# A change to a kernel

A Trainium2 kernel in Tile. Each change is traced through the code before it is run; then its result is given, and at the end why.

## The inputs

From the reference program:

~~~python
D_MODEL = 2048
BATCH = 1
SEQ = 256
DEPTH = 2
HEAD_DIM = 128
GRID_W = 64
NA_HEADS = 8
NA_WIDTH = NA_HEADS * HEAD_DIM
NA_WIN_R = 8
NA_WIN_C = 16
WA_HEADS = 8
WA_KV_HEADS = 2
WA_WIDTH = WA_HEADS * HEAD_DIM
WA_KV_WIDTH = WA_KV_HEADS * HEAD_DIM
WA_WINDOW = 128
WA_BLOCK = 128
MIX_WIDTH = NA_WIDTH + WA_WIDTH
PROJ_SPLITS = (NA_WIDTH, NA_WIDTH, NA_WIDTH, WA_WIDTH, WA_KV_WIDTH, WA_KV_WIDTH)
PROJ_WIDTH = sum(PROJ_SPLITS)
D_FF = 5632
CONV_W = 3
ROPE_THETA = 10000.0
EPS = 1e-6
NEG = -1e30
kernel_name = "hybrid_na_swa_convffn_encoder"
_drawn_inputs = setup_inputs
def setup_inputs(seed: int = 0) -> dict:
    key = jax.random.key(seed)
    ks = jax.random.split(key, 20)
    f32 = jnp.float32
    nrm = lambda k, shp, sc: jax.random.normal(k, shp, f32) * sc
    centre = jnp.zeros((CONV_W, 1), f32).at[CONV_W // 2].set(1.0)
    return {
        "x": nrm(ks[0], (BATCH, SEQ, D_MODEL), 1.0),
        "positions": jnp.arange(SEQ, dtype=jnp.int32),
        "ln1_g": 1.0 + nrm(ks[1], (DEPTH, D_MODEL), 0.02),
        "w_in": nrm(ks[2], (DEPTH, D_MODEL, PROJ_WIDTH), D_MODEL ** -0.5),
        "qn_a": 1.0 + nrm(ks[3], (DEPTH, HEAD_DIM), 0.02),
        "kn_a": 1.0 + nrm(ks[4], (DEPTH, HEAD_DIM), 0.02),
        "rpb": nrm(ks[5], (DEPTH, NA_HEADS, 2 * NA_WIN_R - 1, 2 * NA_WIN_C - 1), 0.1),
        "qn_b": 1.0 + nrm(ks[6], (DEPTH, HEAD_DIM), 0.02),
        "kn_b": 1.0 + nrm(ks[7], (DEPTH, HEAD_DIM), 0.02),
        "sink": nrm(ks[8], (DEPTH, WA_HEADS), 0.5),
        "on_a": 1.0 + nrm(ks[9], (DEPTH, NA_WIDTH), 0.02),
        "on_b": 1.0 + nrm(ks[10], (DEPTH, WA_WIDTH), 0.02),
        "w_out": nrm(ks[11], (DEPTH, MIX_WIDTH, D_MODEL), 0.5 * MIX_WIDTH ** -0.5),
        "ln2_g": 1.0 + nrm(ks[12], (DEPTH, D_MODEL), 0.02),
        "w_up": nrm(ks[13], (DEPTH, D_MODEL, 2 * D_FF), D_MODEL ** -0.5),
        "conv_w": centre[None] + nrm(ks[14], (DEPTH, CONV_W, 2 * D_FF), 0.3),
        "conv_b": nrm(ks[15], (DEPTH, 2 * D_FF), 0.01),
        "w_down": nrm(ks[16], (DEPTH, D_FF, D_MODEL), 0.5 * D_FF ** -0.5),
    }
def setup_inputs(seed=0):
    import zlib
    import numpy as np
    out = dict(_drawn_inputs(seed))
    spreads = {}
    factors = {'ln1_g': 2.709,
     'qn_a': 8.0,
     'kn_a': 8.0,
     'qn_b': 7.474,
     'kn_b': 7.626,
     'sink': 8.0,
     'on_a': 5.636,
     'on_b': 5.418,
     'ln2_g': 4.459,
     'conv_b': 8.0}
    for name, (base, spread) in spreads.items():
        noise = np.random.default_rng([zlib.crc32(name.encode()), seed]).standard_normal(out[name].shape)
        drawn = base * np.exp(spread * noise) if base else spread * noise
        out[name] = __import__('jax').numpy.asarray(drawn.astype(out[name].dtype))
    for name, factor in factors.items():
        out[name] = (out[name] * factor).astype(out[name].dtype)
    return out
~~~

## The kernel

This version passes the check below. Parts that the changes do not touch are left out, as marked.

~~~python
import math
from contextlib import ExitStack
import numpy as np
import concourse.bass as bass
import concourse.tile as tile
from concourse import mybir
from concourse._compat import with_exitstack
from concourse.masks import make_identity
F32 = mybir.dt.float32
F32R = mybir.dt.float32r
I32 = mybir.dt.int32
AF = mybir.ActivationFunctionType
ALU = mybir.AluOpType
AX = mybir.AxisListType
P = 128
L = 2
T = 256
TT = T // P
D = 2048
KD = D // P
HD = 128
NH = 8
GRID_W = 64
WIN_R = 8
WIN_C = 16
WINDOW = 128
FF = 5632
NF = FF // P
FG = 4
PART = 8
CHUNKS = (8, 8, 8, 8, 8, 4)
MIDS = 17
NB = 4
EPS = 1e-6
NEG = -1e30
JOBS = ("va0", "kvb", "qb0", "qb1", "ka0", "qa0", "qa1", "ka1", "va1")
NJ = len(JOBS)
KW = T // 2 + WIN_C // 2 * (T // GRID_W)
SCALE = 1.0 / math.sqrt(HD)
LOAD_AHEAD = 3
SPLIT_AHEAD = 4
AHEAD_PRIO = 40
SHIFT = 48
UP_AT = 56
WARM = 14
@with_exitstack
def encoder_kernel(
    ctx: ExitStack,
    tc: tile.TileContext,
    a: dict,
    out: bass.AP,
):
    nc = tc.nc
    const = ctx.enter_context(tc.tile_pool(name="const", bufs=1))
    wp = ctx.enter_context(tc.tile_pool(name="wp", bufs=2))
    act = ctx.enter_context(tc.tile_pool(name="act", bufs=1))
    work = ctx.enter_context(tc.tile_pool(name="work", bufs=2))
    psum = ctx.enter_context(tc.tile_pool(name="psum", bufs=4, space=bass.MemoryType.PSUM))
    def load_const(name, shape, src, dt=F32):
        t = const.tile(shape, dt, name=name)
        nc.sync.dma_start(out=t, in_=src)
        return t
    x = const.tile([P, TT, D], F32, name="x")
    const.tile([P, SHIFT], F32, name="shift")
    head = const.tile([P, 2 * L * KD + 2 * T], F32, name="head")
    ln_g = head[:, 0:2 * L * KD].rearrange("p (w l k) -> p w l k", w=2, l=L)
    ident = const.tile([P, P], F32, name="ident")
    make_identity(nc, ident)
    ones = const.tile([P, P], F32, name="ones")
    nc.vector.memset(ones, 1.0)
    power = const.tile([P, TT * 4], F32, name="power")
    nc.vector.memset(power, -0.5)
    halfpi = const.tile([P, 1], F32, name="halfpi")
    nc.vector.memset(halfpi, math.pi / 2)
    def mm(ps, lhsT, rhs, start, stop):
        nc.tensor.matmul(ps, lhsT, rhs, start=start, stop=stop, skip_group_check=True)
    def rsqrt(ps, inv_n, dst, tag):
        v = work.tile(list(dst.shape), F32, name="v_" + tag, bufs=1)
        nc.vector.tensor_scalar(v, ps, inv_n, EPS, op0=ALU.mult, op1=ALU.add)
        e = power[:, 0:math.prod(dst.shape[1:])]
        if len(dst.shape) == 3:
            e = e.rearrange("p (t h) -> p t h", t=TT)
        nc.gpsimd.tensor_tensor(dst, v, e, op=ALU.pow)
    def split(hi, lo, src, scale=None):
        if scale is None:
            high = nc.scalar.activation(hi, src, AF.Copy)
            nc.vector.tensor_sub(lo, src, hi.bitcast(F32))
        else:
            high = nc.scalar.activation(hi, src, AF.Copy, scale=scale)
            nc.vector.scalar_tensor_tensor(lo, src, scale, hi.bitcast(F32),
                                           op0=ALU.mult, op1=ALU.subtract)
        return high
    def add_square(acc, src, first):
        sq = acc if first else work.tile([P, T], F32, name="sq", bufs=2)
        nc.scalar.activation(sq, src, AF.Square)
        if not first:
            nc.gpsimd.tensor_add(acc, acc, sq)
    xs = {}
    st = {}
    def prep_x(l, which, k, src):
        xs[k] = act.tile([P, 2, T], F32R, name=f"xs{k}")
        split(xs[k][:, 0], xs[k][:, 1], src, ln_g[:, which, l, k:k + 1])
    def square_x(nb):
        if nb == 0:
            st["ss"] = act.tile([P, TT, NB], F32, name="ss_x")
        for tt in range(TT):
            sq = work.tile([P, TT, T], F32, name="prob", bufs=2)
            nc.scalar.activation(sq.rearrange("p t n -> p (t n)"), x[:, tt, nb * 512:(nb + 1) * 512], AF.Square,
                                 accum_out=st["ss"][:, tt, nb:nb + 1])
    def turn_x(l, which, nb):
        for k in range(4 * nb, 4 * nb + 4, 2):
            ps = psum.tile([P, 2, T], F32, name="S", bufs=2)
            for j in range(2):
                for tt in range(TT):
                    nc.tensor.transpose(ps[:, j, tt * P:(tt + 1) * P], x[:, tt, (k + j) * P:(k + j + 1) * P], ident)
            for j in range(2):
                prep_x(l, which, k + j, ps[:, j, :])
    def stat_x(which):
        v = work.tile([P, TT], F32, name="ssum", bufs=2)
        nc.vector.reduce_sum(v, st["ss"], axis=AX.X)
        st["r1"] = act.tile([P, TT], F32, name="r1")
        rsqrt(v, 1.0 / D, st["r1"], "c2")
        if which == 1:
            d = work.tile([P, 4, HD], F32, name="tq", bufs=2)
            for tt in range(TT):
                nc.vector.tensor_scalar(d[:, tt], ident, st["r1"][:, tt:tt + 1], None, op0=ALU.mult)
            ps = psum.tile([P, T], F32, name="pv", bufs=1)
            mm(ps, ones, d[:, 0:TT].rearrange("p t d -> p (t d)"), True, True)
            st["r2"] = act.tile([P, T], F32, name="acc_b")
            nc.scalar.activation(st["r2"], ps, AF.Copy)
    def stat_o(grp):
        ps = psum.tile([P, TT], F32, name="pv", bufs=1)
        for tt in range(TT):
            mm(ps[:, tt:tt + 1], acc_o[grp][:, tt * P:(tt + 1) * P], ones[:, 0:1], True, True)
        st["ro"] = act.tile([P, TT], F32, name="ro", bufs=2)
        rsqrt(ps, 1.0 / (NH * HD), st["ro"], "c2")
    rope = {}
    def rope_base():
        W = [P, TT, HD // 2]
        posf = const.tile([P, TT], F32, name="posf")
        nc.vector.tensor_copy(posf, par["pos"])
        tmp = work.tile([P, 4, HD], F32, name="tq", bufs=2)
        r, k1, k2, r1 = (tmp[:, i].rearrange("p (t d) -> p t d", t=TT) for i in range(4))
        for tt in range(TT):
# ... lines 145 to 149 left out
        for _ in range(8):
# ... lines 151 to 155 left out
        def nearest(dst, src, unit):
            magic = 1.5 * 2.0 ** 23 * unit
            nc.vector.tensor_scalar(dst, src, i2p, magic, op0=ALU.mult, op1=ALU.add)
            nc.vector.tensor_scalar(dst, dst, magic, None, op0=ALU.subtract)
        def less(dst, k, c):
            nc.vector.scalar_tensor_tensor(dst, k, -c, dst, op0=ALU.mult, op1=ALU.add)
# ... lines 162 to 177 left out
        sin = const.tile(W, F32, name="sin")
        cos = const.tile(W, F32, name="cos")
# ... lines 180 to 183 left out
    def load_qk_g(l):
        par["qk_g"] = act.tile([P, 4, HD], F32, name="qk_g")
        nc.sync.dma_start(out=par["qk_g"], in_=a["qk_g"][l].partition_broadcast(P))
    def rope_tables(l):
        h = HD // 2
        for n, w, s in (("q", 2, SCALE), ("k", 3, 1.0)):
            ta = act.tile([P, TT, HD], F32, name=f"ta_{n}")
            tb = act.tile([P, TT, HD], F32, name=f"tb_{n}")
# ... lines 192 to 197 left out
        gq = act.tile([P, HD], F32, name="gq")
        nc.vector.tensor_scalar(gq, par["qk_g"][:, 0], SCALE, None, op0=ALU.mult)
        rope["ga"] = gq, par["qk_g"][:, 1]
    qT, kT, V, acc_o = {}, {}, {}, {}
    os = {}
    def evac_v(ps, cols, key):
        n = len(range(*cols.indices(512)))
        if key[0] == "b":
            V[key] = act.tile([P, 2, TT, n], F32R, name="v_b", bufs=1)
            for tt in range(TT):
                split(V[key][:, 0, tt], V[key][:, 1, tt], ps[:, tt, cols], st["r1"][:, tt:tt + 1])
            return
        v = act.tile([P, TT, n], F32, name="v_a", bufs=1)
        for tt in range(TT):
            nc.scalar.activation(v[:, tt, :], ps[:, tt, cols], AF.Copy, scale=st["r1"][:, tt:tt + 1])
        V[key] = v
    def evac_qk(ps, nh, kind):
# ... lines 215 to 217 left out
        ss = work.tile([P, TT, 4], F32, name="ss", bufs=2)
        for tt in range(TT):
            q = work.tile([P, 4, HD], F32, name="qtok", bufs=3)[:, :nh, :]
            nc.scalar.activation(q, ps[:, tt, :n].rearrange("p (h d) -> p h d", h=nh), AF.Copy,
                                 scale=st["r1"][:, tt:tt + 1])
            sq = work.tile([P, 4, HD], F32, name="tq", bufs=2)[:, :nh, :]
# ... lines 224 to 226 left out
        if nh < 4:
            ssv = work.tile([P, TT, nh], F32, name="ssk", bufs=1)
            nc.vector.tensor_copy(ssv, ss[:, :, :nh])
            ss = ssv
        r = work.tile([P, TT, nh], F32, name=f"r_qk{nh}", bufs=2)
        rsqrt(ss, 1.0 / HD, r, f"qk{nh}")
        for tt in range(TT):
# ... lines 234 to 238 left out
            else:
                ta, tb = rope["q" if isq else "k"]
                h = HD // 2
                t = work.tile([P, 4, HD], F32, name="tq", bufs=2)[:, :nh, :]
# ... lines 243 to 247 left out
    def transpose_qk(qn, nh, store, base, bufs, tag, two_parts):
        for p in range(0, nh, 2):
            ps = psum.tile([P, 2, T], F32, name="tr", bufs=1)
# ... lines 251 to 253 left out
            if two_parts:
                t = [act.tile([P, 2, T], F32R, name=n, bufs=k) for n, k in ((tag, bufs), ("mid", MIDS))]
# ... lines 256 to 258 left out
            else:
                t = act.tile([P, 2, T], F32, name=tag, bufs=bufs)
# ... lines 261 to 264 left out
    def load_bias(l, h):
        b = work.tile([P, TT, KW], F32, name="bias", bufs=2)
        nc.sync.dma_start(out=b, in_=a["bias"][l, h])
        sm["bias", h] = b
    def thrice(ps, w, mv, first, last):
        for i, (p, m) in enumerate(((0, 0), (1, 0), (0, 1))):
            mm(ps, w[p], mv[m], first and i == 0, last and i == 2)
    def scores(l, grp, h):
        q = qT[grp, h]
        k = kT[grp, h if grp == "a" else h // 4]
        ps = psum.tile([P, TT, T], F32, name="S", bufs=2)
# ... lines 276 to 280 left out
        else:
            p = work.tile([P, TT, T], F32, name="prob", bufs=2)
# ... lines 283 to 286 left out
        for tt in range(TT):
# ... lines 288 to 291 left out
        nm = work.tile([P, TT], F32, name="nm", bufs=3)
        rs = work.tile([P, TT], F32, name="rs", bufs=3)
        for tt in range(TT):
            nc.vector.tensor_tensor_reduce(p[:, tt, keys[tt]], ps[:, tt, 0:n], b[:, tt, :], -1.0, init,
                                           ALU.add, ALU.min, nm[:, tt:tt + 1])
        for tt in range(TT):
            nc.scalar.activation(p[:, tt, keys[tt]], p[:, tt, keys[tt]], AF.Exp, scale=-1.0,
                                 bias=nm[:, tt:tt + 1], accum_out=rs[:, tt:tt + 1])
        if grp == "b":
            es = work.tile([P, TT], F32, name="es", bufs=2)
# ... lines 302 to 304 left out
        for tt in range(TT):
            nc.vector.tensor_scalar(p[:, tt, keys[tt]], p[:, tt, keys[tt]], rs[:, tt:tt + 1], None, op0=ALU.mult)
        sm[grp, h] = p
    def transpose_p(grp, h):
        p = sm.pop((grp, h))
        ps = psum.tile([P, TT, T], F32, name="tr", bufs=1)
# ... lines 311 to 313 left out
        if grp == "a":
            t = work.tile([P, TT, T], F32, name="pT", bufs=4)
# ... lines 316 to 318 left out
        else:
            t = [work.tile([P, TT, T], F32R, name="pT", bufs=4) for _ in range(2)]
            split(*t, ps)
        sm["T", grp, h] = t
    def values(l, grp, h):
        t = sm.pop(("T", grp, h))
        ps = psum.tile([P, T], F32, name="pv", bufs=1)
# ... lines 326 to 334 left out
        if h == 0:
            acc_o[grp] = act.tile([P, T], F32, name=f"acc_{grp}")
        k = g * NH + h
        os[k] = act.tile([P, 2, T], F32R, name="mid", bufs=MIDS)
        split(os[k][:, 0], os[k][:, 1], ps, par["on_g"][:, l, g, h:h + 1])
        add_square(acc_o[grp], ps, h == 0)
    quanta = []
    side = {}
    def at(q, f, *args, half=1):
        side.setdefault((q, half), []).append((f, args))
    def two(ps, w_h, w_l, mv, first, last):
        mm(ps, w_h, mv, first, False)
        mm(ps[:, 1], w_l, mv[:, 0], False, last)
    def three(ps, terms, hv, lv, first, last, apart=False):
        n = len(terms)
        order = [(x_part, w, tt) for x_part, w in ((0, hv), (1, hv), (0, lv)) for tt in range(TT)]
        if apart:
            order.sort(key=lambda o: o[2])
        for x_part, w, tt in order:
            for i, x2 in enumerate(terms):
                mm(ps[:, tt], x2[:, x_part, tt * P:(tt + 1) * P], w[:, i],
                   first and w is hv and x_part == 0 and i == 0, last and w is lv and i == n - 1)
    cur = {}
    def banks(key, first):
        if first:
            cur[key] = psum.tile([P, TT, 512], F32, name="mm", bufs=2)
        return cur[key]
    def q_win(l, j, u):
        def body(q, half, hi, lo):
            ps = banks("in", u == 0 and half == 0)
            hv, lv = (w.rearrange("p (k n) -> p k n", k=2) for w in (hi, lo))
            k = 4 * u + 2 * half
            three(ps, (xs[k], xs[k + 1]), hv, lv, k == 0, k == KD - 2)
            if half == 0:
                return
            if u == 0 and j == 0 and l > 0:
                load_qk_g(l)
            if u == 2 and j == 1:
                rope_tables(l)
            if u == 3:
                if l == 0 and j == 0:
                    at(q + 4, done_win, q, l, j, ps, half=0)
                else:
                    done_win(q, l, j, ps)
        return body
    def done_win(q, l, j, ps):
# ... lines 381 to 388 left out
        else:
# ... lines 390 to 394 left out
            if name in ("qb0", "qb1", "qa0", "ka1"):
                for i in range(4):
# ... lines 397 to 402 left out
                    at(s + (4 if grp == "a" else 3), values, l, grp, h)
    def add_x(nb, ps, r=None):
        xv = x[:, :, nb * 512:(nb + 1) * 512]
        if r is None and not isinstance(ps, _Both):
            nc.vector.tensor_add(xv, xv, ps)
        elif r is None:
            for tt in range(TT):
                nc.vector.tensor_add(xv[:, tt], xv[:, tt], ps[:, tt])
        else:
            for tt in range(TT):
                nc.vector.scalar_tensor_tensor(xv[:, tt], ps[:, tt], r[:, tt:tt + 1], xv[:, tt],
                                               op0=ALU.mult, op1=ALU.add)
    def q_wout(l, grp, nb, u):
        def body(q, half, hi, lo):
            g = 0 if grp == "a" else 1
            ps = banks("out", u == 0 and half == 0)
            hv, lv = (w.rearrange("p (k n) -> p k n", k=2) for w in (hi, lo))
            h = 4 * u + 2 * half
            three(ps, (os[g * NH + h], os[g * NH + h + 1]), hv, lv, h == 0, h == NH - 2)
            if nb == 0 and u == 0 and half == 1:
                stat_o(grp)
            if u == 1 and half == 1:
                if grp == "b":
                    add_x(nb, ps, st["ro"])
                else:
                    whole_x(q, l, 1, nb, ps, st["ro"])
        return body
    def whole_x(q, l, which, nb, ps, r=None, after=(1, 0)):
        with tc.high_priority(offset=4 * AHEAD_PRIO if nb == NB - 1 else 0):
            add_x(nb, ps, r)
        at(q + after[0], square_x, nb, half=after[1])
        at(q + after[0], turn_x, l, which, nb, half=after[1])
        if nb == NB - 1:
            at(q + 1, stat_x, which)
    gs = {}
    def q_up(l, f, u):
        def body(q, half, hi, lo):
            if u == 0 and half == 0:
                cur["up"] = psum.tile([P, 2, 2, T], F32, name="mm", bufs=2)
            ps = cur["up"]
            hv, lv = (w.rearrange("p (k j n) -> p k j n", k=4, j=2) for w in (hi, lo))
            for j in range(2):
                for kk in range(4):
                    k = 8 * u + 4 * half + kk
                    two(ps[:, j], hv[:, kk, j], lv[:, kk, j], xs[k], k == 0, k == KD - 1)
            if u == 1 and half == 1:
                with tc.high_priority(offset=4 * AHEAD_PRIO if f == NF - 1 else 0):
                    glu(l, f, ps)
        return body
    def glu(l, f, ps):
        ux = halo[f % 2]
        r = T // GRID_W
        t = work.tile([P, 2, T], F32, name="prob", bufs=2)
        nc.scalar.activation(t, ps[:, :, 0], AF.Copy)
        nc.vector.tensor_add(t, t, ps[:, :, 1])
        st["u"] = nc.vector.tensor_mul(ux[:, :, r:r + T], t, st["r2"][:, None, :].to_broadcast([P, 2, T]))
        nc.gpsimd.tensor_copy(ux[:, :, 1:r], ux[:, :, T:T + r - 1])
        nc.gpsimd.tensor_copy(ux[:, :, T + r:T + 2 * r - 1], ux[:, :, r + 1:2 * r])
        y = work.tile([P, 2, T], F32, name="pT", bufs=4)
        for j in range(2):
            c = j * NF + f
            w0, w1, w2, b = (par["conv"][:, l, i, c:c + 1] for i in range(4))
            nc.scalar.activation(y[:, j, :], ux[:, j, r:r + T], AF.Identity, scale=w1, bias=b)
            for w, o in ((w0, 0), (w2, 2 * r)):
                nc.vector.scalar_tensor_tensor(y[:, j, :], ux[:, j, o:o + T], w, y[:, j, :],
                                               op0=ALU.mult, op1=ALU.add)
        nc.scalar.activation(t[:, 0, :], y[:, 0, :], AF.Silu)
        m = work.tile([P, T], F32, name="bias", bufs=2)
        nc.vector.tensor_mul(m, t[:, 0, :], y[:, 1, :])
        gs[f] = act.tile([P, 2, T], F32R, name="mid", bufs=MIDS)
        split(gs[f][:, 0], gs[f][:, 1], m)
        ms[f] = m
        if f % 2 and f < NF // PART * PART:
            sums_mid(f // 2, ms.pop(f - 1), ms.pop(f))
    ms, ss = {}, {}
    def sums_mid(p, m1, m2):
        a, b = slice(0, P), slice(P, T)
        v = work.tile([P, 4, HD], F32, name="tq", bufs=2)
        nc.vector.tensor_add(v[:, 0], m1[:, b], m2[:, b])
        nc.vector.tensor_sub(v[:, 1], v[:, 0], m1[:, a])
        nc.vector.tensor_sub(v[:, 2], m1[:, a], m1[:, b])
        nc.vector.tensor_sub(v[:, 3], m2[:, a], v[:, 1])
        for i in range(2):
            t = act.tile([P, 2, T], F32R, name="mid", bufs=MIDS)
            split(t[:, 0], t[:, 1], v[:, 2 * i:2 * i + 2].rearrange("p j n -> p (j n)"))
            for j in range(2):
                ss[p, 2 * i + j] = t[:, :, j * P:(j + 1) * P]
    def q_seven(l, c, i):
        f = sum(CHUNKS[:c]) + 2 * i
        p = f // 2
        a, b = slice(0, P), slice(P, T)
        def body(q, part, hi, lo):
            if i == 0 and part == 0:
                t = psum.tile([P, 2, 512], F32, name="mm", bufs=2)
                ps = {1: t[:, 0], 6: t[:, 1]}
                for n, name, k in ((5, "S", 2), (7, "S", 2), (3, "tr", 1), (4, "pv", 1)):
                    ps[n] = psum.tile([P, 512], F32, name=name, bufs=k)
                cur["seven"] = ps
            ps = cur["seven"]
            hv, lv = (w.rearrange("p (k n) -> p k n", k=2) for w in (hi, lo))
            todo = (((3, ss[p, 3]), (1, gs[f][:, :, a])),
                    ((7, ss[p, 2]), (5, ss[p, 0])),
                    ((4, gs[f + 1][:, :, b]), (6, ss[p, 1])))[part]
            for j, (n, x2) in enumerate(todo):
                for x_part, w in ((0, hv), (1, hv), (0, lv)):
                    mm(ps[n], x2[:, x_part], w[:, j], i == 0 and x_part == 0 and w is hv,
                       i == PART // 2 - 1 and w is lv)
            if i == PART // 2 - 1 and part == 2:
                with tc.high_priority(offset=AHEAD_PRIO):
                    add_seven(ps)
        return body
    def add_seven(ps):
        t = work.tile([P, 4, HD], F32, name="tq", bufs=2).rearrange("p a d -> p (a d)")
        x11, x12 = x[:, 0, 0:512], x[:, 0, 512:1024]
        x21, x_2, x2_ = x[:, 1, 0:512], x[:, :, 512:1024], x[:, 1, 0:1024].rearrange("p (j n) -> p j n", j=2)
        both = lambda v: v[:, None, :].to_broadcast([P, 2, 512])
        nc.vector.tensor_add(x11, x11, ps[1])
        nc.scalar.activation(t, ps[1], AF.Copy)
        nc.vector.tensor_add(t, t, ps[6])
        nc.vector.tensor_add(x12, x12, t)
        nc.vector.tensor_add(x12, x12, ps[3])
        nc.vector.tensor_add(x_2, x_2, both(ps[5]))
        nc.vector.tensor_add(t, t, ps[7])
        nc.vector.tensor_add(x2_, x2_, both(t))
        nc.vector.tensor_sub(x21, x21, ps[4])
    def q_plain(l, c):
        f0 = sum(CHUNKS[:c])
        def body(q, half, hi, lo):
            if half == 0:
                cur["dn"] = psum.tile([P, TT, 512], F32, name="mm", bufs=2)
            ps = cur["dn"][:, 0]
            hv, lv = (w.rearrange("p (k n) -> p k n", k=2) for w in (hi, lo))
            for x_part, w in ((0, hv), (1, hv), (0, lv)):
                for i in range(2):
                    mm(ps, gs[f0 + 4 * half + 2 * i + 1][:, x_part, 0:P], w[:, i],
                       half == 0 and i == 0 and x_part == 0 and w is hv, half == 1 and i == 1 and w is lv)
            if half == 1:
                xv = x[:, 0, 0:512]
                nc.vector.tensor_add(xv, xv, ps)
        return body
    def q_down(l, c, nb, g):
        f0, nf = sum(CHUNKS[:c]), CHUNKS[c]
        def body(q, half, hi, lo):
            names = {2: ("tr", "pv"), 3: ("S", "S") if l == L - 1 else ()}.get(nb, ())
            if nf < PART and names:
                if half == 0:
                    cur["end", nb] = _Both(*(psum.tile([P, 512], F32, name=n, bufs=names.count(n)) for n in names))
                ps = cur["end", nb]
            else:
                ps = cur["dn"] if nf == PART else banks(("dn", nb), g == 0 and half == 0)
            hv, lv = (w.rearrange("p (k n) -> p k n", k=2) for w in (hi, lo))
            i = FG * g + 2 * half
            three(ps, (gs[f0 + i], gs[f0 + i + 1]), hv, lv, i == 0, i == nf - 2,
                  l == L - 1 and c == len(CHUNKS) - 1 and i == nf - 2)
            if g < nf // FG - 1 or half == 0:
                return
            if c < len(CHUNKS) - 1:
                add_x(nb, ps)
            elif l + 1 < L:
                whole_x(q, l + 1, 0, nb, ps, after=((2, 1), (2, 0), (1, 1), (1, 1))[nb])
            else:
                n = 2 if nb == NB - 1 else 1
                for tt in range(TT):
                    xv = x[:, tt, nb * 512:(nb + 1) * 512]
                    nc.vector.tensor_add(xv, xv, ps[:, tt])
                    for i in range(n):
                        m = slice(nb * 512 + i * 512 // n, nb * 512 + (i + 1) * 512 // n)
                        (nc.sync, nc.scalar)[i].dma_start(out=out[:, tt, m], in_=x[:, tt, m])
        return body
    ends = []
    for l in range(L):
        for j in range(NJ):
            for u in range(4):
                quanta.append((a["w_in"][l, j, u], q_win(l, j, u), ""))
        for grp in "ba":
            for nb in range(NB):
                for u in range(2):
                    quanta.append((a["w_out"][l, 0 if grp == "a" else 1, nb, u], q_wout(l, grp, nb, u), ""))
        f = 0
        for c, nf in enumerate(CHUNKS):
            end = min(sum(CHUNKS[:c + 1]) + 1, NF)
            while f < end:
                for u in range(2):
                    quanta.append((a["w_up"][l, f, u], q_up(l, f, u), "up"))
                f += 1
            down = lambda nb, g: (a["w_down"][l, sum(CHUNKS[:c]) // FG + g, nb], q_down(l, c, nb, g), "")
            if nf == PART:
                quanta.append((a["w_plain"][l, c], q_plain(l, c), ""))
                for i in range(PART // 2):
                    quanta.append((a["w_seven"][l, c, i], q_seven(l, c, i), "seven"))
                    quanta.append(down(2 + i // 2, i % 2))
            else:
                for nb in range(NB):
                    quanta.append(down(nb, 0)[:2] + ("turn" if nb == 0 else "",))
                ends.append(len(quanta) - NB - 1)
    steps = [(q, h) for q in range(len(quanta)) for h in range(3 if quanta[q][2] == "seven" else 2)]
    for s in [s for s, (q, h) in enumerate(steps) if quanta[q][2] == "turn" and h == 0]:
        steps[s:s + 6] = steps[s:s + 6:2] + steps[s + 1:s + 6:2]
    raw, hl, left, loads, highs = {}, {}, {}, {}, {}
    def load(q, parts=1):
        if q < len(quanta):
            raw[q] = wp.tile([P, 2048], F32, name="raw", bufs=3)
            left[q] = 3 if quanta[q][2] == "seven" else 2
            m = 2048 // parts
            for j in range(parts):
                loads[q] = nc.sync.dma_start(out=raw[q][:, j * m:(j + 1) * m], in_=quanta[q][0][:, j * m:(j + 1) * m])
    def split_seven(w, part, hi, lo):
        hv, lv = (t.rearrange("p (k n) -> p k n", k=2) for t in (hi, lo))
        if part == 1:
            nc.vector.tensor_sub(w[:, 1:3], w[:, 1:3], w[:, 2:4])
            nc.vector.tensor_add(w[:, 3], w[:, 3], w[:, 1])
            nc.vector.tensor_sub(w[:, 0], w[:, 3], w[:, 0])
        return split(hv, lv, (w[:, 1::2], w[:, 1:3], w[:, 0::3])[part])
    def split_w(s, parts=1):
        if s < len(steps):
            q, half = steps[s]
            kind = quanta[q][2]
            o = UP_AT if kind == "up" else 0
            hl[s] = tuple(wp.tile([P, 1024 + 64], F32R, name=t, bufs=SPLIT_AHEAD + 1)[:, o:o + 1024]
                          for t in ("whi", "wlo"))
            with tc.high_priority(offset=AHEAD_PRIO if s >= KD // 2 else 0):
                if kind == "seven":
                    highs[s] = split_seven(raw[q].rearrange("p (k n) -> p k n", k=4), half, *hl[s])
                else:
                    m = 1024 // parts
                    for j in range(parts):
                        highs[s] = split(*(t[:, j * m:(j + 1) * m] for t in hl[s]),
                                         raw[q][:, half * 1024 + j * m:half * 1024 + (j + 1) * m])
            left[q] -= 1
            if left[q] == 0:
                del raw[q]
                load(q + LOAD_AHEAD)
    xT = []
    nc.scalar.dma_start(out=head, in_=a["head"])
    for i in range(KD // 2):
        if i == 0:
            xT.append(head[:, 2 * L * KD:].rearrange("p (j t) -> p j t", j=2))
            continue
        xT.append(act.tile([P, 2, T], F32, name="mid", bufs=MIDS))
        if i < 4:
            nc.scalar.dma_start(out=xT[i], in_=a["xT"][:, 2 * i:2 * i + 2, :])
        if i == 1:
            nc.scalar.activation(const.tile([P, 1], F32, name="junk"), halfpi, AF.Copy)
    def first_x(i):
        for j in range(2):
            prep_x(0, 0, 2 * i + j, xT[i][:, j, :])
    load(0, 4)
    for i in range(4, KD // 2):
        nc.sync.dma_start(out=xT[i], in_=a["xT"][:, 2 * i:2 * i + 2, :])
        if i % 2:
            load(i // 2 - 1)
    par = {}
    def load_x(nb):
        n = slice(nb * 512, (nb + 1) * 512)
        with tc.issue_after(loads[LOAD_AHEAD + nb].ins):
            nc.sync.dma_start(out=x[:, :, n], in_=a["x"][:, :, n])
    def square_first(nb):
        with tc.issue_after(highs[2 * (LOAD_AHEAD + nb) + 1].ins):
            square_x(nb)
    def load_rest():
        with tc.issue_after(loads[LOAD_AHEAD + NB].ins):
            load_small()
    def load_small():
        par["mask_b"] = xT[0]
        nc.sync.dma_start(out=par["mask_b"], in_=a["mask_b"])
        for n, shape, src in (
                ("sink", [P, L * NH], a["sink"].partition_broadcast(P)),
                ("on_g", [P, L, 2, NH], a["on_g"]),
                ("conv", [P, L, 4, 2 * NF], a["conv"])):
            par[n] = load_const(n, shape, src)
        par["nsink"] = const.tile([P, L * NH], F32, name="nsink")
        nc.vector.tensor_scalar(par["nsink"], par["sink"], -1.0, None, op0=ALU.mult)
    prob_a = []
    halo = []
    for i in range(2):
        halo.append(const.tile([P, 2, T + 2 * T // GRID_W], F32, name=f"halo{i}"))
        nc.gpsimd.memset(halo[i], 0.0)
    for i in range(3):
        prob_a.append(const.tile([P, TT, T], F32, name=f"prob_a{i}"))
        nc.gpsimd.memset(prob_a[i], 0.0)
    ps = psum.tile([P, T], F32, name="pv", bufs=1)
    for i in range(WARM):
        mm(ps[:, 0:P], ones, ones, True, True)
    for i in range(SPLIT_AHEAD):
        first_x(i)
        split_w(i, 2 if i == 0 else 1)
    for n, shape, dt, src in (
            ("pos", [P, TT], I32, a["pos"]),
            ("inv", [P, HD // 2], F32, a["inv"].partition_broadcast(P))):
        par[n] = load_const(n, shape, src, dt)
    load_qk_g(0)
    for nb in range(NB):
        at(1 + nb, load_x, nb, half=0)
        at(3 + nb, square_first, nb, half=0)
    at(7, stat_x, 0, half=0)
    at(5, load_rest)
    turn = rope_base()
    for i in range(12):
        at(4 + i // 6, next, turn, None, half=(i // 3) % 2)
    for s, (q, half) in enumerate(steps):
        if s + SPLIT_AHEAD < KD // 2:
            first_x(s + SPLIT_AHEAD)
        if q in ends and half == 1:
            quanta[q][1](q, half, *hl.pop(s))
            with tc.issue_after(st["u"].ins):
                split_w(s + SPLIT_AHEAD)
        else:
            split_w(s + SPLIT_AHEAD)
            quanta[q][1](q, half, *hl.pop(s))
        for f, args in side.pop((q, half), []):
            f(*args)
class _Both:
    def __init__(self, *tiles):
        self.tiles = tiles
    def __getitem__(self, i):
        return self.tiles[i[1]][i[0]]
class _Keyed:
    def __init__(self, d, k):
        self.d, self.k = d, k
    def __setitem__(self, i, v):
        self.d[self.k, i] = v
def _layout(inputs):
    f = {k: np.asarray(v) for k, v in inputs.items()}
    c = np.ascontiguousarray
    o = {}
    rows = T // GRID_W
    down = np.arange(T).reshape(rows, GRID_W).T.reshape(-1)
    o["x"] = c(f["x"][0][down].reshape(TT, P, D).transpose(1, 0, 2))
    o["xT"] = c(f["x"][0][down].T.reshape(KD, P, T).transpose(1, 0, 2))
    o["pos"] = c(f["positions"][down].reshape(TT, P).T)
    d = HD
    inv = np.float32(10000.0) ** (-np.arange(0, d, 2, dtype=np.float32) / np.float32(d))
    o["inv"] = inv.astype(np.float32)
    ln_g = np.stack([f["ln1_g"], f["ln2_g"]]).reshape(2, L, KD, P).transpose(3, 0, 1, 2)
    o["head"] = c(np.concatenate([ln_g.reshape(P, -1), o["xT"][:, :2].reshape(P, -1)], 1))
    o["qk_g"] = c(np.stack([f["qn_a"], f["kn_a"], f["qn_b"], f["kn_b"]], 1))
    o["sink"] = c(f["sink"].reshape(-1))
    o["on_g"] = c(np.stack([f["on_a"], f["on_b"]], 1).reshape(L, 2, NH, P).transpose(3, 0, 1, 2))
    conv = np.concatenate([f["conv_w"], f["conv_b"][:, None]], 1)
    o["conv"] = c(conv.reshape(L, 4, 2 * NF, P).transpose(3, 0, 1, 2))
    w = f["w_in"]
    qa, ka, va, qb = (w[:, :, i * 1024:(i + 1) * 1024] for i in range(4))
    kvb = w[:, :, 4096:]
    h = slice(0, 512), slice(512, 1024)
    js = {"kvb": kvb, "qb0": qb[..., h[0]], "qb1": qb[..., h[1]], "va0": va[..., h[0]], "va1": va[..., h[1]],
          "ka0": ka[..., h[0]], "ka1": ka[..., h[1]], "qa0": qa[..., h[0]], "qa1": qa[..., h[1]]}
    wi = np.stack([js[j] for j in JOBS], 1)
    o["w_in"] = c(wi.reshape(L, NJ, 4, 4, P, 512).transpose(0, 1, 2, 4, 3, 5)).reshape(L, NJ, 4, P, 2048)
    o["w_out"] = c(f["w_out"].reshape(L, 2, 2, 4, P, NB, 512).transpose(0, 1, 5, 2, 4, 3, 6)).reshape(
        L, 2, NB, 2, P, 2048)
    o["w_up"] = c(f["w_up"].reshape(L, 2, 8, P, 2, NF, P).transpose(0, 5, 1, 3, 2, 4, 6)).reshape(
        L, NF, 2, P, 2048)
    wd = f["w_down"]
    n = NF // PART
    four = wd[:, :n * PART * P, :1024].reshape(L, n, PART // 2, 2, P, 2, 512)
    o["w_seven"] = c(np.stack([four[:, :, :, k, :, m] for k, m in ((1, 0), (1, 1), (0, 1), (0, 0))], 4)).reshape(
        L, n, PART // 2, P, 2048)
    o["w_plain"] = c(four[:, :, :, 1, :, 0].transpose(0, 1, 3, 2, 4)).reshape(L, n, P, 2048)
    o["w_down"] = c(f["w_down"].reshape(L, NF // FG, FG, P, NB, 512).transpose(0, 1, 4, 3, 2, 5)).reshape(
        L, NF // FG, NB, P, 2048)
    r, cc = np.arange(T) // GRID_W, np.arange(T) % GRID_W
    wr = min(WIN_R, rows)
    r0 = np.clip(r - wr // 2, 0, rows - wr)
    c0 = np.clip(cc - WIN_C // 2, 0, GRID_W - WIN_C)
    inside = ((cc[None] >= c0[:, None]) & (cc[None] < c0[:, None] + WIN_C)
              & (r[None] >= r0[:, None]) & (r[None] < r0[:, None] + wr))
    dr = np.clip(r[None] - r[:, None], -(WIN_R - 1), WIN_R - 1) + WIN_R - 1
    dc = np.clip(cc[None] - cc[:, None], -(WIN_C - 1), WIN_C - 1) + WIN_C - 1
    bias = np.full((L, NH, T, T), NEG, np.float32)
    bias[:, :, inside] = f["rpb"][:, :, dr[inside], dc[inside]]
    bias = bias[:, :, down][:, :, :, down]
    bias = np.stack([bias[:, :, tt * P:(tt + 1) * P, tt * (T - KW):tt * (T - KW) + KW] for tt in range(TT)], 2)
    o["bias"] = c(bias.transpose(0, 1, 3, 2, 4))
    i = np.arange(T)
    mb = np.where(np.abs(i[:, None] - i[None]) <= WINDOW, np.float32(0), np.float32(NEG))
    mb = mb[down][:, down]
    o["mask_b"] = c(mb.reshape(TT, P, T).transpose(1, 0, 2).astype(np.float32))
    return o
def kernel(**inputs):
    import concourse.bacc as _bacc
# ... lines 783 to 786 left out
    for name, arr in _layout(inputs).items():
        arrays[f"in_{name}"] = arr
        args[name] = nc.dram_tensor(f"in_{name}", arr.shape, mybir.dt.from_np(arr.dtype),
                                    kind="ExternalInput").ap()
    out = nc.dram_tensor("out_0", (P, TT, D), F32, kind="ExternalOutput").ap()
# ... lines 792 to 797 left out
~~~

## The check

Each version is built for the chip and then run in the instruction-level simulator with its race detector on. The run must end, and the outputs must be finite and agree with the reference within bounds. A version can fail by a data race, a semaphore race, a deadlock, NaN or inf, wrong values, a read of memory that it has not written, or a refusal by the build. The simulator fills memory that was never written with NaN and refuses most reads of bytes that still belong to an earlier tile. Tile gives a tile its slot at its first write; tiles of one tag take their slots in the order in which the code first writes them, while other ready work may be reordered; a deadlock over slots is found when the kernel is built.

## Change 1, to the kernel above

~~~diff
--- before.py
+++ after.py
@@ -27,8 +27,7 @@
 FF = 5632
 NF = FF // P
 FG = 4
-PART = 8
-CHUNKS = (8, 8, 8, 8, 8, 4)
+CHUNKS = (8, 8, 8, 8, 12)
 MIDS = 17
 NB = 4
 EPS = 1e-6
@@ -43,6 +42,7 @@
 SHIFT = 48
 UP_AT = 56
 WARM = 14
+SPARE = 3 * (("qT", 3),) + 2 * (("kT", 2),) + (("kTb", 1), ("v_a", 1))
 @with_exitstack
 def encoder_kernel(
     ctx: ExitStack,
@@ -102,7 +102,7 @@
         split(xs[k][:, 0], xs[k][:, 1], src, ln_g[:, which, l, k:k + 1])
     def square_x(nb):
         if nb == 0:
-            st["ss"] = act.tile([P, TT, NB], F32, name="ss_x")
+            st["ss"] = act.tile([P, TT, NB + 24], F32, name="ss_x")[:, :, 0:NB]
         for tt in range(TT):
             sq = work.tile([P, TT, T], F32, name="prob", bufs=2)
             nc.scalar.activation(sq.rearrange("p t n -> p (t n)"), x[:, tt, nb * 512:(nb + 1) * 512], AF.Square,
@@ -435,6 +435,16 @@
         if nb == NB - 1:
             at(q + 1, stat_x, which)
     gs = {}
+    count = {}
+    def middle(l, f):
+        name, bufs = "mid", MIDS
+        if f >= NF - CHUNKS[-1]:
+            k = count[l] = count.get(l, 0) + 1
+            if k > MIDS:
+                name, bufs = SPARE[k - MIDS - 1]
+        if name == "v_a":
+            return act.tile([P, 2, 2, T], F32R, name=name, bufs=bufs)[:, 0]
+        return act.tile([P, 2, T], F32R, name=name, bufs=bufs)
     def q_up(l, f, u):
         def body(q, half, hi, lo):
             if u == 0 and half == 0:
@@ -446,8 +456,7 @@
                     k = 8 * u + 4 * half + kk
                     two(ps[:, j], hv[:, kk, j], lv[:, kk, j], xs[k], k == 0, k == KD - 1)
             if u == 1 and half == 1:
-                with tc.high_priority(offset=4 * AHEAD_PRIO if f == NF - 1 else 0):
-                    glu(l, f, ps)
+                glu(l, f, ps)
         return body
     def glu(l, f, ps):
         ux = halo[f % 2]
@@ -455,7 +464,7 @@
         t = work.tile([P, 2, T], F32, name="prob", bufs=2)
         nc.scalar.activation(t, ps[:, :, 0], AF.Copy)
         nc.vector.tensor_add(t, t, ps[:, :, 1])
-        st["u"] = nc.vector.tensor_mul(ux[:, :, r:r + T], t, st["r2"][:, None, :].to_broadcast([P, 2, T]))
+        nc.vector.tensor_mul(ux[:, :, r:r + T], t, st["r2"][:, None, :].to_broadcast([P, 2, T]))
         nc.gpsimd.tensor_copy(ux[:, :, 1:r], ux[:, :, T:T + r - 1])
         nc.gpsimd.tensor_copy(ux[:, :, T + r:T + 2 * r - 1], ux[:, :, r + 1:2 * r])
         y = work.tile([P, 2, T], F32, name="pT", bufs=4)
@@ -469,13 +478,13 @@
         nc.scalar.activation(t[:, 0, :], y[:, 0, :], AF.Silu)
         m = work.tile([P, T], F32, name="bias", bufs=2)
         nc.vector.tensor_mul(m, t[:, 0, :], y[:, 1, :])
-        gs[f] = act.tile([P, 2, T], F32R, name="mid", bufs=MIDS)
+        gs[f] = middle(l, f)
         split(gs[f][:, 0], gs[f][:, 1], m)
         ms[f] = m
-        if f % 2 and f < NF // PART * PART:
-            sums_mid(f // 2, ms.pop(f - 1), ms.pop(f))
+        if f % 2:
+            sums_mid(l, f // 2, ms.pop(f - 1), ms.pop(f))
     ms, ss = {}, {}
-    def sums_mid(p, m1, m2):
+    def sums_mid(l, p, m1, m2):
         a, b = slice(0, P), slice(P, T)
         v = work.tile([P, 4, HD], F32, name="tq", bufs=2)
         nc.vector.tensor_add(v[:, 0], m1[:, b], m2[:, b])
@@ -483,13 +492,14 @@
         nc.vector.tensor_sub(v[:, 2], m1[:, a], m1[:, b])
         nc.vector.tensor_sub(v[:, 3], m2[:, a], v[:, 1])
         for i in range(2):
-            t = act.tile([P, 2, T], F32R, name="mid", bufs=MIDS)
+            t = middle(l, 2 * p)
             split(t[:, 0], t[:, 1], v[:, 2 * i:2 * i + 2].rearrange("p j n -> p (j n)"))
             for j in range(2):
                 ss[p, 2 * i + j] = t[:, :, j * P:(j + 1) * P]
     def q_seven(l, c, i):
         f = sum(CHUNKS[:c]) + 2 * i
         p = f // 2
+        n_pairs = CHUNKS[c] // 2
         a, b = slice(0, P), slice(P, T)
         def body(q, part, hi, lo):
             if i == 0 and part == 0:
@@ -506,10 +516,13 @@
             for j, (n, x2) in enumerate(todo):
                 for x_part, w in ((0, hv), (1, hv), (0, lv)):
                     mm(ps[n], x2[:, x_part], w[:, j], i == 0 and x_part == 0 and w is hv,
-                       i == PART // 2 - 1 and w is lv)
-            if i == PART // 2 - 1 and part == 2:
+                       i == n_pairs - 1 and w is lv)
+            if i == n_pairs - 1 and part == 2:
                 with tc.high_priority(offset=AHEAD_PRIO):
                     add_seven(ps)
+                if c == len(CHUNKS) - 1:
+                    for nb in range(2):
+                        leave_x(q, l, nb, ((2, 1), (3, 0))[nb])
         return body
     def add_seven(ps):
         t = work.tile([P, 4, HD], F32, name="tq", bufs=2).rearrange("p a d -> p (a d)")
@@ -525,8 +538,18 @@
         nc.vector.tensor_add(t, t, ps[7])
         nc.vector.tensor_add(x2_, x2_, both(t))
         nc.vector.tensor_sub(x21, x21, ps[4])
-    def q_plain(l, c):
-        f0 = sum(CHUNKS[:c])
+    def leave_x(q, l, nb, after):
+        if l + 1 < L:
+            at(q + after[0], square_x, nb, half=after[1])
+            at(q + after[0], turn_x, l + 1, 0, nb, half=after[1])
+            if nb == NB - 1:
+                at(q + after[0], stat_x, 0)
+        else:
+            m = slice(nb * 512, (nb + 1) * 512)
+            for tt in range(TT):
+                nc.sync.dma_start(out=out[:, tt, m], in_=x[:, tt, m])
+    def q_plain(l, c, n=2):
+        f0 = sum(CHUNKS[:c]) + (8 if n == 1 else 0)
         def body(q, half, hi, lo):
             if half == 0:
                 cur["dn"] = psum.tile([P, TT, 512], F32, name="mm", bufs=2)
@@ -535,41 +558,41 @@
             for x_part, w in ((0, hv), (1, hv), (0, lv)):
                 for i in range(2):
                     mm(ps, gs[f0 + 4 * half + 2 * i + 1][:, x_part, 0:P], w[:, i],
-                       half == 0 and i == 0 and x_part == 0 and w is hv, half == 1 and i == 1 and w is lv)
-            if half == 1:
+                       half == 0 and i == 0 and x_part == 0 and w is hv, half == n - 1 and i == 1 and w is lv)
+            if half == n - 1:
                 xv = x[:, 0, 0:512]
                 nc.vector.tensor_add(xv, xv, ps)
         return body
     def q_down(l, c, nb, g):
         f0, nf = sum(CHUNKS[:c]), CHUNKS[c]
         def body(q, half, hi, lo):
-            names = {2: ("tr", "pv"), 3: ("S", "S") if l == L - 1 else ()}.get(nb, ())
-            if nf < PART and names:
-                if half == 0:
-                    cur["end", nb] = _Both(*(psum.tile([P, 512], F32, name=n, bufs=names.count(n)) for n in names))
-                ps = cur["end", nb]
-            else:
-                ps = cur["dn"] if nf == PART else banks(("dn", nb), g == 0 and half == 0)
+            ps = cur["dn"]
             hv, lv = (w.rearrange("p (k n) -> p k n", k=2) for w in (hi, lo))
             i = FG * g + 2 * half
-            three(ps, (gs[f0 + i], gs[f0 + i + 1]), hv, lv, i == 0, i == nf - 2,
-                  l == L - 1 and c == len(CHUNKS) - 1 and i == nf - 2)
-            if g < nf // FG - 1 or half == 0:
+            last = l == L - 1 and c == len(CHUNKS) - 1 and nb == NB - 1
+            cut = nf - FG if last else 0
+            if last and i >= cut:
+                if i == cut:
+                    add_x(nb, ps)
+                    cur["end"] = [psum.tile([P, 512], F32, name="S", bufs=2) for _ in range(TT)]
+                ps = _Both(*cur["end"])
+            three(ps, (gs[f0 + i], gs[f0 + i + 1]), hv, lv, i in (0, cut), i in (cut - 2, nf - 2),
+                  last and i == nf - 2)
+            if i < nf - 2:
                 return
-            if c < len(CHUNKS) - 1:
-                add_x(nb, ps)
-            elif l + 1 < L:
-                whole_x(q, l + 1, 0, nb, ps, after=((2, 1), (2, 0), (1, 1), (1, 1))[nb])
-            else:
-                n = 2 if nb == NB - 1 else 1
+            if last:
                 for tt in range(TT):
                     xv = x[:, tt, nb * 512:(nb + 1) * 512]
                     nc.vector.tensor_add(xv, xv, ps[:, tt])
-                    for i in range(n):
-                        m = slice(nb * 512 + i * 512 // n, nb * 512 + (i + 1) * 512 // n)
-                        (nc.sync, nc.scalar)[i].dma_start(out=out[:, tt, m], in_=x[:, tt, m])
+                    for j in range(2):
+                        m = slice(nb * 512 + j * 256, nb * 512 + (j + 1) * 256)
+                        (nc.sync, nc.scalar)[j].dma_start(out=out[:, tt, m], in_=x[:, tt, m])
+                return
+            with tc.high_priority(offset=4 * AHEAD_PRIO if c == len(CHUNKS) - 1 and nb == NB - 1 else 0):
+                add_x(nb, ps)
+            if c == len(CHUNKS) - 1:
+                leave_x(q, l, nb, (8, 1) if nb == 2 else (1, 1))
         return body
-    ends = []
     for l in range(L):
         for j in range(NJ):
             for u in range(4):
@@ -586,24 +609,23 @@
                     quanta.append((a["w_up"][l, f, u], q_up(l, f, u), "up"))
                 f += 1
             down = lambda nb, g: (a["w_down"][l, sum(CHUNKS[:c]) // FG + g, nb], q_down(l, c, nb, g), "")
-            if nf == PART:
-                quanta.append((a["w_plain"][l, c], q_plain(l, c), ""))
-                for i in range(PART // 2):
-                    quanta.append((a["w_seven"][l, c, i], q_seven(l, c, i), "seven"))
-                    quanta.append(down(2 + i // 2, i % 2))
+            seven = lambda i: (a["w_seven"][l, sum(CHUNKS[:c]) // 2 + i], q_seven(l, c, i), "seven")
+            quanta.append((a["w_plain"][l, c], q_plain(l, c), ""))
+            if nf == 8:
+                for i in range(4):
+                    quanta += [seven(i), down(2 + i // 2, i % 2)]
             else:
-                for nb in range(NB):
-                    quanta.append(down(nb, 0)[:2] + ("turn" if nb == 0 else "",))
-                ends.append(len(quanta) - NB - 1)
-    steps = [(q, h) for q in range(len(quanta)) for h in range(3 if quanta[q][2] == "seven" else 2)]
-    for s in [s for s, (q, h) in enumerate(steps) if quanta[q][2] == "turn" and h == 0]:
-        steps[s:s + 6] = steps[s:s + 6:2] + steps[s + 1:s + 6:2]
+                quanta += [seven(0), seven(1), down(2, 0), seven(2), seven(3), down(2, 1), down(2, 2)]
+                quanta.append((a["w_plain"][l, c + 1], q_plain(l, c, 1), "half"))
+                quanta += [seven(4), seven(5), down(3, 0), down(3, 1), down(3, 2)]
+    halves = {"seven": 3, "half": 1}
+    steps = [(q, h) for q in range(len(quanta)) for h in range(halves.get(quanta[q][2], 2))]
     raw, hl, left, loads, highs = {}, {}, {}, {}, {}
     def load(q, parts=1):
         if q < len(quanta):
             raw[q] = wp.tile([P, 2048], F32, name="raw", bufs=3)
-            left[q] = 3 if quanta[q][2] == "seven" else 2
-            m = 2048 // parts
+            left[q] = halves.get(quanta[q][2], 2)
+            m = (1024 if quanta[q][2] == "half" else 2048) // parts
             for j in range(parts):
                 loads[q] = nc.sync.dma_start(out=raw[q][:, j * m:(j + 1) * m], in_=quanta[q][0][:, j * m:(j + 1) * m])
     def split_seven(w, part, hi, lo):
@@ -639,7 +661,7 @@
             xT.append(head[:, 2 * L * KD:].rearrange("p (j t) -> p j t", j=2))
             continue
         xT.append(act.tile([P, 2, T], F32, name="mid", bufs=MIDS))
-        if i < 4:
+        if i < 3:
             nc.scalar.dma_start(out=xT[i], in_=a["xT"][:, 2 * i:2 * i + 2, :])
         if i == 1:
             nc.scalar.activation(const.tile([P, 1], F32, name="junk"), halfpi, AF.Copy)
@@ -647,10 +669,11 @@
         for j in range(2):
             prep_x(0, 0, 2 * i + j, xT[i][:, j, :])
     load(0, 4)
-    for i in range(4, KD // 2):
+    load(1)
+    for i in range(3, KD // 2):
         nc.sync.dma_start(out=xT[i], in_=a["xT"][:, 2 * i:2 * i + 2, :])
-        if i % 2:
-            load(i // 2 - 1)
+        if i == 5:
+            load(2)
     par = {}
     def load_x(nb):
         n = slice(nb * 512, (nb + 1) * 512)
@@ -702,13 +725,8 @@
     for s, (q, half) in enumerate(steps):
         if s + SPLIT_AHEAD < KD // 2:
             first_x(s + SPLIT_AHEAD)
-        if q in ends and half == 1:
-            quanta[q][1](q, half, *hl.pop(s))
-            with tc.issue_after(st["u"].ins):
-                split_w(s + SPLIT_AHEAD)
-        else:
-            split_w(s + SPLIT_AHEAD)
-            quanta[q][1](q, half, *hl.pop(s))
+        split_w(s + SPLIT_AHEAD)
+        quanta[q][1](q, half, *hl.pop(s))
         for f, args in side.pop((q, half), []):
             f(*args)
 class _Both:
@@ -753,11 +771,11 @@
     o["w_up"] = c(f["w_up"].reshape(L, 2, 8, P, 2, NF, P).transpose(0, 5, 1, 3, 2, 4, 6)).reshape(
         L, NF, 2, P, 2048)
     wd = f["w_down"]
-    n = NF // PART
-    four = wd[:, :n * PART * P, :1024].reshape(L, n, PART // 2, 2, P, 2, 512)
-    o["w_seven"] = c(np.stack([four[:, :, :, k, :, m] for k, m in ((1, 0), (1, 1), (0, 1), (0, 0))], 4)).reshape(
-        L, n, PART // 2, P, 2048)
-    o["w_plain"] = c(four[:, :, :, 1, :, 0].transpose(0, 1, 3, 2, 4)).reshape(L, n, P, 2048)
+    four = wd[:, :, :1024].reshape(L, NF // 2, 2, P, 2, 512)
+    o["w_seven"] = c(np.stack([four[:, :, k, :, m] for k, m in ((1, 0), (1, 1), (0, 1), (0, 0))], 3)).reshape(
+        L, NF // 2, P, 2048)
+    pairs = np.minimum(np.arange((NF // 2 + 3) // 4 * 4), NF // 2 - 1)
+    o["w_plain"] = c(four[:, pairs, 1, :, 0].reshape(L, -1, 4, P, 512).transpose(0, 1, 3, 2, 4)).reshape(L, -1, P, 2048)
     o["w_down"] = c(f["w_down"].reshape(L, NF // FG, FG, P, NB, 512).transpose(0, 1, 4, 3, 2, 5)).reshape(
         L, NF // FG, NB, P, 2048)
     r, cc = np.arange(T) // GRID_W, np.arange(T) % GRID_W
~~~

### Trace

1. Hunks in order.
- `CHUNKS = (8, 8, 8, 8, 12)`, `PART` gone, `SPARE` of seven (tag, bufs) pairs.
- `ss_x` becomes `[P, TT, NB + 24]`, sliced to NB columns.
- `middle` picks tag `mid` or a spare; `glu` and `sums_mid` use it, and `st["u"]` and a priority go.
- `q_seven`: stop at `n_pairs - 1`, then `leave_x` for column groups 0 and 1.
- `leave_x` is new: schedules squares, turns and the statistic, or stores `out`.
- `q_plain` takes `n`; `q_down` loses the end banks and gains `cut`, `S` banks and `leave_x`.
- Quanta list: 14 down-side quanta for the last chunk, kind `half`; the step reordering and `ends` go.
- `load`: 1024 columns for `half`; startup DMA order changes.
- `_layout`: `w_seven` and `w_plain` built over 22 pairs.

2. Are there enough middle tiles? The chunk sum is 8*4 + 12 = 44 = NF. The last chunk needs 12 `gs` and 2*6 sum tiles, 24 in all, and 17 + 7 = 24. f=32 is computed before chunk 3's down: 16 live tiles plus one is 17, which fits. Count k=17 is f=40, k=18 is f=41 (`qT`), 19 and 20 are sums (`qT`), 21 and 22 `kT`, 23 `kTb`, 24 `v_a`. The `v_a` spare is 2*2*256*4 = 4096 bytes, equal to `[P, 2, 512]` F32. The call sites giving tags to `transpose_qk` are left out. The attention readers of those tags precede the MLP in code order, so no wait cycle shows here.

3. Are the PSUM groups intact? Last chunk, nb=2: `three` runs with i = 0,2,4,...,10, start at i=0, and stop also falls at 10. `cut` is 0, so `cut - 2` = -2 never matches. For layer 1, nb=3, `cut` = 8: stop at 6, `add_x` at 8, then a fresh start in two `S` banks. `_Both.__getitem__` turns `ps[:, tt]` into tile tt. The `S` banks of `seven` were consumed by `add_seven` in quantum 10, before quantum 13. `mm` holds the seven pair and one `dn` tile; the `half` quantum's `dn` takes the slot left after `add_x(2)` at quantum 7. These slots close in code order.

4. Does the `half` quantum touch unwritten raw bytes? It loads `m = 1024` columns and has one step, `half * 1024` = 0, reading 0:1024. `left[q]` = 1, so it releases and loads the next one. With n=1 it reads `gs[f0 + 8 + 1]` and `gs[f0 + 8 + 3]`, f=41 and 43, both written. Closed by those indices.

5. Startup: `load(0, 4)`, `load(1)`, and `load(2)` at i=5 fill three `raw` slots. `load(3)` follows when quantum 0's second split drops `left[0]` to 0, during the initial four splits, so `loads[3]` exists at `at(1, load_x, 0)`. `xT[3]` moves to the sync queue and is first read by `first_x(3)`; Tile orders that read behind its DMA.

6. When does each column group of x leave the last chunk in layer 0? Number its quanta from 0: plain 0, seven0 1, seven1 2, down(2,0) 3, seven2 4, seven3 5, down(2,1) 6, down(2,2) 7, half 8, seven4 9, seven5 10, down(3,0) 11, down(3,1) 12, down(3,2) 13. Layer 1's first four `q_win` quanta are 14, 15, 16, 17.
- nb=0: 10+2, half 1: (12,1). `square_x(0)` allocates `ss_x` here.
- nb=1: 10+3, half 0: (13,0).
- nb=2: from 7 with `(8, 1)`: (15,1).
- nb=3: from 13 with `(1, 1)`: (14,1).
Turns: `q_win` u=2 at quantum 16 needs `xs[8]`, and (15,1) side work is emitted after quantum 15's second half, so `xs[8..11]` are in time. `xs[12..15]` are earlier still.

7. Is the statistic ready? `if nb == NB - 1: at(q + after[0], stat_x, 0)` runs with q=13, after[0]=1 and default `half=1`, so at (14,1), behind `square_x(3)` and `turn_x(..., 3)`. `stat_x` does `nc.vector.reduce_sum(v, st["ss"], axis=AX.X)` over all four columns. Columns 0, 1 and 3 have been written through `accum_out`. Column 2 is written by `square_x(2)` only at (15,1), a later side entry. Could another writer fill it? `st["ss"]` is accessed only by `square_x` and `stat_x`, and nb=0 made a new tile at (12,1). Tile orders a read behind writes traced before it, so the later write becomes a write after this read.

8. What do the bytes of column 2 hold? `ss_x` has one buffer; its former tenant is the tile of layer 0's `which == 1` pass. The new tile has never written `[:, :, 2]` when the reduce runs, so the read takes another tile's bytes, which the simulator refuses. Before the change, `at(q + 1, stat_x, which)` followed nb=2's squares, since the four down quanta were consecutive and nb=2 used (1,1).

9. Layout of `w_seven`: `four` is `[L, 22, 2, P, 2, 512]`; `four[:, :, k, :, m]` uses only integers and slices, giving `[L, 22, P, 512]`, stacked at axis 3 and reshaped to 2048 columns. That agrees with `sum(CHUNKS[:c]) // 2 + i`.

10. Layout of `w_plain`: `pairs` is an array of 24 entries, and `four[:, pairs, 1, :, 0]` mixes it with integers separated by a slice. NumPy then puts the broadcast index axis first: `[24, L, P, 512]`, not `[L, 24, P, 512]`. `.reshape(L, -1, 4, P, 512)` accepts the size silently. Row 1 of layer 0 becomes pair 0 of layer 1 rather than pair 1 of layer 0. The plain products thus use wrong weights from the first chunk on: finite wrong values, which nothing stops before the final comparison.

11. Weighing: two faults are certain. The scrambled `w_plain` yields finite wrong numbers that appear only in the output comparison. The `stat_x` read in step 7 happens at the layer 0 to layer 1 turn on every schedule, because code order fixes it, and it stops the run before any comparison. The forecast is a refused read of `ss_x` column 2, with wrong values standing behind it.

Verdict before the run: it reads memory that it has not written, or goes out of bounds (chance of passing: 2 in 100).

### Result

The version read memory that it had not written, or went out of bounds.

~~~text
RuntimeError: Attempt to read data for sbuf tensor ss_x_9619 (id: 1539) accessed memory that's potentially conflicting with
  - ss_x_2785 (line 105, id: 507)
~~~

## Trying a fix

Steps 7 and 8 found it: `ss_x_9619` is the new tile, `ss_x_2785` its former tenant, both from line 105's tag. The statistic must follow `square_x(2)`, still before quantum 17 needs `r1`. Step 10's `w_plain` slip is mended too, by indexing with `pairs` alone first.

~~~diff
--- before.py
+++ after.py
@@ -544,5 +544,5 @@
             at(q + after[0], turn_x, l + 1, 0, nb, half=after[1])
             if nb == NB - 1:
-                at(q + after[0], stat_x, 0)
+                at(q + after[0] + 1, stat_x, 0)
         else:
             m = slice(nb * 512, (nb + 1) * 512)
@@ -776,5 +776,5 @@
         L, NF // 2, P, 2048)
     pairs = np.minimum(np.arange((NF // 2 + 3) // 4 * 4), NF // 2 - 1)
-    o["w_plain"] = c(four[:, pairs, 1, :, 0].reshape(L, -1, 4, P, 512).transpose(0, 1, 3, 2, 4)).reshape(L, -1, P, 2048)
+    o["w_plain"] = c(four[:, pairs][:, :, 1, :, 0].reshape(L, -1, 4, P, 512).transpose(0, 1, 3, 2, 4)).reshape(L, -1, P, 2048)
     o["w_down"] = c(f["w_down"].reshape(L, NF // FG, FG, P, NB, 512).transpose(0, 1, 4, 3, 2, 5)).reshape(
         L, NF // FG, NB, P, 2048)
~~~

`stat_x` lands at (15,1). The squares of group 2 were registered there at quantum 7, the statistic only at 13, so all four columns precede the reduce. `r1` is ready before `done_win` at (17,1). `four[:, pairs]` gives `[L, 24, 2, P, 2, 512]`, and the second index leaves `[L, 24, P, 512]`, so rows 4 and 5 hold pairs 16 to 19 and 20 to 21. Neither edit adds a tile. The remaining risk is a value fault or a race hidden behind the stopped run. Chance of passing: 90 in 100.

The patched version passed the check.

The run confirms both edits together, and no run tested either alone; the patched version was not run on a chip. It cures the fault: the statistic now follows all four squares, and the plain weights keep layer order. It gives up one quantum of the lead between the statistic and its use at (17,1). Giving nb=2 `(7, 1)` is another place: its work, registered at quantum 7, would precede `stat_x` at (14,1).

## Why change 1 failed

The rule comes from the stated check: the simulator refuses most reads of bytes that still belong to an earlier tile. Tile orders a read only behind writes traced before it, so a write that the code issues after the reduce cannot supply a column to it.

The second rule is NumPy's: when an array and integers index one expression with a slice between them, the broadcast index axis goes first. Indexing with `pairs` alone keeps L in front.

The kernel before change 1 was protected by consecutive down quanta with nb=2 at `(1, 1)`, and its `w_plain` was indexed with integers and slices only.

A chip would be harmed (not run): the layer 1 norm would sum an older square for a quarter of the columns, giving wrong `r1` without an error.

The trace in hindsight. Steps 6 to 8 decided it: (15,1) against (14,1), the unwritten column, and the slot's former tenant. The message confirms the tiles and the kind of refusal.

The second fault, in step 10, also recounts: 48 blocks reshape silently, and pair 1 of layer 0 gives way to pair 0 of layer 1. The patched version does not have it. Its effect alone was not run, since the refused read stopped the failing version first.

Step 2 rested partly on left-out call sites for the tags of `transpose_qk`. The patched version leaves `SPARE` as it was and passes, which settles that doubt for the check.

To carry over. When a change reorders work queued by offsets, compute the absolute step of every partial writer and of the reader that combines them, not just of the last-numbered part. When an array index is mixed with integers across a slice, write out the resulting NumPy axis order.
